# A change to a kernel

A Trainium2 kernel in raw Bass. Each change is traced through the code before it is run; then its result is given, and at the end why.

## The inputs

From the reference program:

~~~python
D_MODEL = 1024
BATCH = 1
SEQ = 256
DEPTH = 1
ATT_HEADS = 8
HEAD_DIM = 64
ATT_WIDTH = ATT_HEADS * HEAD_DIM
CONV_GROUPS = 8
CONV_WIDTH = D_MODEL - ATT_WIDTH
CONV_K = 3
FFN_CONV_K = 3
D_FF = 2816
Q_BLOCK = 128
RMS_EPS = 1e-6
IN_COLS = 3 * ATT_WIDTH + 3 * CONV_WIDTH + 2 * D_MODEL
IN_SPLITS = (ATT_WIDTH, 2 * ATT_WIDTH, 3 * ATT_WIDTH,
             3 * ATT_WIDTH + CONV_WIDTH, 3 * ATT_WIDTH + 2 * CONV_WIDTH,
             3 * ATT_WIDTH + 3 * CONV_WIDTH, 3 * ATT_WIDTH + 3 * CONV_WIDTH + D_MODEL)
GDN_HEADS = 8
GDN_DK = 128
GDN_DV = 128
GDN_CONV = 4
GDN_CHUNK = 64
FOX_HEADS = 8
FOX_DH = 128
FOX_BLOCK = 128
D_FF_2 = 4 * D_MODEL
EPS = 1e-6
GDN_QK_W = GDN_HEADS * GDN_DK
GDN_V_W = GDN_HEADS * GDN_DV
FOX_W = FOX_HEADS * FOX_DH
IN_SPLITS_2 = (GDN_QK_W, GDN_QK_W, GDN_V_W, GDN_V_W, GDN_HEADS, GDN_HEADS,
             FOX_W, FOX_W, FOX_W, FOX_HEADS, D_MODEL, D_MODEL)
N_IN = sum(IN_SPLITS_2)
_drawn_inputs = setup_inputs
def setup_inputs(seed=0):
    out = dict(first_inputs(seed))
    for name, value in second_inputs(seed + 1).items():
        if name != "x":
            out[name + "_2"] = value
    return out
def setup_inputs(seed=0):
    import zlib
    import numpy as np
    out = dict(_drawn_inputs(seed))
    spreads = {}
    factors = {'norm_mix_g_2': 7.848,
     'gdn_norm_g_2': 8.0,
     'fox_q_norm_g_2': 21.394,
     'fox_k_norm_g_2': 8.0,
     'norm_mlp_g_2': 16.811}
    for name, (base, spread) in spreads.items():
        noise = np.random.default_rng([zlib.crc32(name.encode()), seed]).standard_normal(out[name].shape)
        drawn = base * np.exp(spread * noise) if base else spread * noise
        out[name] = __import__('jax').numpy.asarray(drawn.astype(out[name].dtype))
    for name, factor in factors.items():
        out[name] = (out[name] * factor).astype(out[name].dtype)
    return out
~~~

## The kernel

This version passes the check below. Parts that the changes do not touch are left out, as marked.

~~~python
from contextlib import ExitStack
import concourse.bass as bass
from concourse import mybir
F32 = mybir.dt.float32
F32R = mybir.dt.float32r
ALU = mybir.AluOpType
ACT = mybir.ActivationFunctionType
AX = mybir.AxisListType.X
P = 128
T = 256
D = 1024
DC = D // P
NH = 8
# ... lines 14 to 33 left out
        self.sem, self.names = sem, names
    def __call__(self, name, n=0):
        return self.sem, n * len(self.names) + self.names.index(name) + 1
class Side:
    def __init__(self):
        self.now = []
    def add(self, work):
        self.now.append(work)
    def tick(self):
        for work in list(self.now):
            if next(work, self) is self:
                self.now.remove(work)
def decays_at(r):
    return 4 + 7 * r + 9 * (r == 3)
class Ticks:
    def __init__(self):
        self.now = 0
    def to(self, n):
        assert n >= self.now
        for _ in range(n - self.now):
# ... lines 54 to 69 stand in the diff
def two_blocks(nc, x, norm_mix_pre, w_in, conv_mix_w, w_att_branch, w_conv_branch, w_out, norm_mix_post,
               norm_ffn_pre, w_up, conv_ffn_w, w_down, norm_ffn_post, norm_mix_g_2, w_in_2, gdn_conv_w_2,
               gdn_a_log_2, gdn_dt_bias_2, gdn_norm_g_2, fox_q_norm_g_2, fox_k_norm_g_2, fox_f_bias_2,
               w_proj_gdn_2, w_proj_fox_2, w_out_2, norm_mlp_g_2, w_up_2, w_down_2, out):
    ctx = ExitStack()
    with ctx:
        base = 16640
        off = {"p": 0}
        def at(name, shape, o, dt=F32):
            return nc.alloc_sbuf_tensor_at(name, list(shape), dt, offset=base + int(o))
        def fixed(name, shape, dt=F32):
            n = 4
            for s in shape[1:]:
                n *= s
            t = at(name, shape, off["p"], dt)
            off["p"] += (n + 31) // 32 * 32
            return t
        def sem(name):
            return ctx.enter_context(nc.semaphore(name))
        def steps(name, *names):
            return Steps(sem(name), *names)
# ... lines 91 to 103 left out
        FG = fixed("fg", [P, 2, D])
        GP = fixed("gp", [P, D])
        ident = fixed("ident", [P, P])
# ... lines 107 to 158 left out
        gkq = reg("gkq", [P, 8, 2, T], 0)
# ... lines 160 to 168 left out
        CX = reg("CX", [NH, 2, T], 56.25)
        GR = reg("GR", [P, NH, T], 60, place=MOVES)
        CS = reg("CS", [P, NH, T], 68, place=MOVES)
        sums = nc.dram_tensor("sums", [2, NH, T], F32)
# ... lines 173 to 176 left out
        E0 = FG[:].rearrange("p a (h t) -> p (a h) t", t=T)
        E1 = GP[:].rearrange("p (h t) -> p h t", h=8)
        (G_g, G_beta, G_G, G_G2, G_cross, G_os, G_lf, G_sq, G_sk, G_D, G_Dd, G_rt) = (gv_[:, i, :, :] for i in range(12))
        G_gl, G_fac = G_os, G_lf
        last1 = reg("last1", [P, 8, 2, P], 24)
# ... lines 182 to 197 left out
        sgb = [reg(f"sgb{i}", [P, 2, T], 76 + 2 * i, place=MOVES) for i in range(2)]
        f2H = reg("f2H", [P, FC2, T], 0, F32R, place=STAYS)
        f2L = reg("f2L", [P, FC2, T], 32, F32R, place=STAYS)
        rr = [reg(f"rr{i}", [P, 2, T], 64 + 2 * i, place=STAYS) for i in range(3)]
        PS = [ctx.enter_context(nc.psum_tensor(f"ps{i}", [P, 512], F32)) for i in range(8)]
        def turn_of(n):
            return int(n > 0)
        def x2_part(t, a, h):
            return t[:, 4 * h:4 * h + 4, a * P:(a + 1) * P]
        def x2_ps(a, h):
            return PS[3 + 2 * a + h][:].rearrange("p (c t) -> p c t", c=4)
        def flat(ap):
            return ap.rearrange("p c t -> p (c t)")
        def mid(ap, n):
            return ap.unsqueeze(1).broadcast_to([ap.shape[0], n, ap.shape[1]])
        def last(ap, n):
            return ap.unsqueeze(2).broadcast_to([ap.shape[0], ap.shape[1], n])
# ... lines 215 to 220 stand in the diff
            return gv[:, j, a] if k == 2 else gkq[:, j, k, a]
        def heads4(ap):
            return ap.rearrange("p (h t) -> p h t", h=4)
        ld_x = [sem(f"ld_x{a}") for a in range(2)]
        ld_r, ld_rows, ld_hb, ld_gp, ld_gn, ld_gsw, stored = (
            sem(n) for n in ("ld_r", "ld_rows", "ld_hb", "ld_gp", "ld_gn", "ld_gsw", "stored"))
        N_ROWS = 14
        raw = [sem(f"raw_in{i}") for i in range(NRAW)]
        raw_rest = sem("raw_in_rest")
        hi = steps("w_hi", "half")
        lo = steps("w_lo", "half")
        lop = steps("w_lo_pool", "half")
        mm = steps("mm_end", "part")
        cst = steps("constants", "id0", "id", "np", "on", "tri0", "tri", "mka0", "mka1", "mka", "uf0", "uf", "ui0", "ui1", "ui", *(f"uv{k}" for k in range(6)),
                    "ul0", "ul", "ob0", "ob", "mk0", "mk1", "mk", "ml0",
                    *(f"ml{i}{k}" for i in range(2) for k in "abc"), "mlh", "m0", "m1", "m2", "pp")
        nsq = steps("norm_sq", "sq")
        nrs = steps("norm_rstd", "var", "pow")
        nsc = steps("norm_scaled", "lo", "up")
        ntr = steps("norm_turned", "turn")
# ... lines 241 to 255 left out
        cva = steps("conv_act", "cc", "y0", "y1", "hi")
# ... lines 257 to 266 left out
        fca = steps("up_conv_act", "y0", "y1")
# ... lines 268 to 274 left out
        spe = steps("small_pe", "proj", "turn", "cum", "gs")
        sdv = steps("small_dve", "gst", "gsl", "gsm", "x1", "mx1", "sp1", "na", "g", "mx2", "sp2", "x2", "mx3", "sp3", "lf", "c1", "c2",
# ... lines 277 to 283 left out
        fnsq = steps("fqk_sq", "sq")
        fnr = steps("fqk_sum", "red")
        fnd = steps("fqk_scaled", "s")
        fnp = [steps("fq_rstd", "a", "b", "c"), steps("fk_rstd", "a", "b")]
        fnt = steps("fqk_turned", "t")
        fnk = steps("fqk_done", "fin")
        fvv = steps("fv_kept", "v")
        fox_pe = [steps(f"fox_pe{i}", "s", "t", "o") for i in range(2)]
        fox_act = [steps(f"fox_act{i}", "x0", "x1", "n0", "n1", "sT", "oh") for i in range(2)]
        fox_dve = [steps(f"fox_dve{i}", "b0", "b1", "mask", "r0", "r1", "rec", "ol") for i in range(2)]
        sums_out, sums_in, gates_in = (sem(n) for n in ("sums_out", "sums_in", "gates_in"))
        gca = steps("gdn_conv_act", "y0", "y1")
        gcd = steps("gdn_conv_dve", "y10", "y20", "y30", "y11", "y21", "y31")
        gsl = steps("gdn_silu", "k", "q", "v")
        gnt = steps("gdn_turned", "t")
        gns = steps("gdn_squared", "s")
        gnr = steps("gdn_summed", "r")
# ... lines 301 to 307 stand in the diff
        b16 = steps("blocks_inverse", "m", "s")
        levels = range(len(LEVELS))
        ch_pe = [steps(f"chain_pe{i}", "tv", *(f"{k}{i}" for i in levels for k in ("t", "p", "y"))) for i in range(4)]
        ch_act = [steps(f"chain_act{i}", *(f"T{i}" for i in levels)) for i in range(4)]
        ch_dve = [steps(f"chain_dve{i}", "rv", *(f"{k}{i}" for i in levels for k in ("U", "Y"))) for i in range(4)]
        ch_start = [steps(f"chain_start{i}", "Y") for i in range(4)]
        so_pe = [steps(f"solve_pe{i}", "W0", "Z", "o0", "W1", "o1") for i in range(2)]
        so_act = [steps(f"solve_act{i}", "W0", "o0", "W1", "o1") for i in range(2)]
        so_dve = [steps(f"solve_dve{i}", "R1") for i in range(2)]
        onA = steps("o_sq", "sq")
        onD = steps("o_dve", "red", "s2", "os", "sc")
        onP = steps("o_pow", "fa")
        otp = steps("o_turned", "t")
        otd = steps("o_gated", "g", "lo")
        oth = steps("o_hi", "hi")
        gb = steps("gate_fox", "g")
        yb = steps("y_fox", "y")
# ... lines 325 to 502 left out
        def gpsimd(e):
# ... lines 504 to 519 left out
            def constants():
                memset(ident[:], 0.0)
                select(ident[:], ALU.not_equal, 1.0, 0, [[-1, P]], 1)
# ... lines 523 to 604 left out
            def decays():
                at = Ticks()
                for r in range(4):
                    yield from at.to(decays_at(r) + 5)
# ... lines 609 to 611 left out
                    signals(e.tensor_tensor(v, v, mid(UF[:], 4), ALU.mult), epl)
            def fox_norm(n):
                k, i, a = n // 4, n % 4, n % 2
                hs = slice(4 * (i // 2), 4 * (i // 2) + 4)
                sums, root = ((G_sq, G_sk)[k][:, a, hs], (G_D, G_Dd)[k][:, a, hs])
# ... lines 617 to 619 left out
                signals(e.tensor_scalar(sums, sums, 1.0 / 128, 1e-6, ALU.mult, ALU.add), fnp[k])
                in_turn()
                signals(e.tensor_tensor(root, sums, npow[:, 0:4], ALU.pow), fnp[k])
                if k == 0:
                    in_turn()
                    signals(e.tensor_scalar(root, root, 128 ** -0.5, None, ALU.mult), fnp[k])
            def gdn():
                at = Ticks()
                yield from at.to(8)
                for s in range(2):
                    e.wait_ge(*fox_dve[s]("ol", 3))
                in_turn()
                signals(e.memset(Y16[:], 0.0), b16p)
                in_turn()
                signals(e.memset(Y16[:].rearrange("p i j -> p (i j)")[:, 0::17], 1.0), b16p)
                yield from at.to(squares_at(3) + 4)
                e.wait_ge(*gnd("e"))
# ... lines 637 to 645 stand in the diff
                e.wait_ge(*onD("os", a))
                in_turn()
                signals(e.tensor_tensor(G_fac[:, a, :], G_os[:, a, :], npow[:, 0:8], ALU.pow), onP)
            constants()
            for a in range(2):
                rstd(nrs, a, ss[:, a:a + 1], nsq("sq", a))
            low(0)
            side.add(late_constants())
            for u in range(AHEAD1[0]):
                unit(u)
            low(BEHIND1[0])
            for a in range(2):
                post_rstd(0, a)
                e.wait_ge(*px("x", a))
                rstd(nrs, a, ss[:, a:a + 1], nsq("sq", 2 + a))
            for i in range(2, FC1):
                unit(U_UP + i)
# ... lines 663 to 698 left out
        def vector(e):
# ... lines 700 to 799 left out
            def conv_mix(i):
# ... lines 801 to 804 left out
                for j in range(2):
                    e.wait_ge(*cva(f"y{j}", i))
                    mac(cvy[:, j, 1:T], pp[:, j, 0:T - 1], wc(j, 1), cvy[:, j, 1:T]).then_inc(cvd.sem)
                    e.wait_ge(*cvd(f"y1{j}", i))
# ... lines 809 to 821 left out
            def up_conv(v, every=2):
                i = v // 2
                ps, dst, cbase = main_ps(U_UP + v), (ya, yg)[v % 2][i % 2], (CG["cfa"], CG["cfg"])[v % 2]
                for j in range(2):
                    for d in (1, 2):
                        c = cbase + FC1 * (2 - d) + 2 * i + j
                        e.wait_ge(*(fca("y1", v) if d == 1 else fcd(f"y1{j}", v)))
# ... lines 829 to 839 left out
            def small():
# ... lines 841 to 845 left out
                e.wait_ge(*spe("turn"))
# ... lines 847 to 854 left out
                e.tensor_tensor(G_g, gsm[:, :, 0:8], mid(hb[:, 0, :], 2), ALU.add).then_inc(sdv.sem)
# ... lines 856 to 862 left out
                e.tensor_tensor(G_g, G_G, mid(hb[:, 1, :], 2), ALU.mult).then_inc(sdv.sem)
# ... lines 864 to 867 left out
                e.tensor_tensor(gsm[:, :, 16:24], gsm[:, :, 16:24], mid(hb[:, 2, :], 2), ALU.add).then_inc(sdv.sem)
# ... lines 869 to 876 left out
                copy(CX[:, 1, :], PS[4][0:NH, 256:512]).then_inc(sdv.sem)
                e.tensor_scalar(CX[:, 0, :], PS[4][0:NH, 0:256], -1.0, None, ALU.mult).then_inc(sdv.sem)
# ... lines 879 to 881 left out
            def decays():
                at = Ticks()
                for r in range(4):
                    yield from at.to(decays_at(r))
# ... lines 886 to 894 left out
            def fox_norm(n):
                k, i, a = n // 4, n % 4, n % 2
                hs = slice(4 * (i // 2), 4 * (i // 2) + 4)
                sums, root = ((G_sq, G_sk)[k][:, a, hs], (G_D, G_Dd)[k][:, a, hs])
# ... lines 899 to 907 left out
            def fox_attention(s):
# ... lines 909 to 914 left out
                for i in range(4):
# ... lines 916 to 920 left out
                    for n, (u, v) in enumerate(halves):
                        e.scalar_tensor_tensor(sc[:, u:v], S[:, u:v], G_D[:, n, h:h + 1], CS[:, h, 0:v - u], ALU.mult, ALU.add
# ... lines 923 to 929 left out
                    e.wait_ge(*fox_act[s]("x1", i))
# ... lines 931 to 935 left out
            def gdn_conv(v):
                ps = main_ps(U_GK + v)
                c0 = CG["gdn"] + 8 * (1, 0, 2)[v // 4] + 2 * (v % 4)
                for j in range(2):
                    for d in (1, 2, 3):
                        c = c0 + j + 24 * (3 - d)
                        dst = half_of(v // 4, slice(d, T), 2 * (v % 4) + j)
                        e.wait_ge(*(gca("y1", v) if d == 1 else gcd(f"y{d - 1}{j}", v)))
                        mac(dst, ps[:, j * 256:j * 256 + T - d], COLS[:, c:c + 1], dst).then_inc(gcd.sem)
                    yield from pause(2)
            def gdn():
                at = Ticks()
                def summed(r):
                    a, hsl = r % 4 // 2, slice(4 * (r % 2), 4 * (r % 2) + 4)
                    e.wait_ge(*gns("s", r))
                    e.tensor_reduce(G_sk[:, a, hsl], sq_of(r), AX, ALU.add).then_inc(gnr.sem)
                for r in range(4):
                    yield from at.to(squares_at(r) + 2)
                    summed(r)
                e.wait_ge(*gnr("r", 3))
                e.tensor_scalar(G_sk, G_sk, 1e-6, None, ALU.add).then_inc(gnd.sem)
                e.wait_ge(*gnd("e"))
                e.reciprocal(G_D, G_sk).then_inc(gnd.sem)
                e.wait_ge(*gnd("i"))
                e.tensor_tensor(G_D, G_D, G_beta, ALU.mult).then_inc(gnd.sem)
# ... lines 961 to 973 stand in the diff
                for m in range(15):
                    n, k = m + 1, 15 - m
                    t = T16[:, 0:n * k].rearrange("p (i j) -> p i j", i=n)
                    v = Y16[:, 0:n, n:16]
                    if m:
                        e.wait_ge(*b16("s", m - 1))
                    e.tensor_tensor(t, Y16[:, 0:n, m:n].broadcast_to([P, n, k]), U16[:, m:n, n:16].broadcast_to([P, n, k]), ALU.mult
                                    ).then_inc(b16.sem)
                    e.wait_ge(*b16("m", m))
                    e.tensor_tensor(v, v, t, ALU.subtract).then_inc(b16.sem)
                    if m % 2:
                        yield from at.to(INVERT + (m + 1) // 2)
                for c in range(4):
                    a, g = c // 2, c % 2
                    yield from at.to(START_Y + c)
                    e.wait_ge(inverses_in, 16)
                    e.wait_ge(*cst("m2"))
                    e.tensor_tensor(Yt[:, a, 4 * g:4 * g + 4, :].rearrange("p h (n j) -> p h n j", j=16),
                                    Yc[:, 8 * a + 4 * g:8 * a + 4 * g + 4, :].unsqueeze(2).broadcast_to([P, 4, 8, 16]),
                                    mid(M16[:], 4).rearrange("p h (n j) -> p h n j", j=16), ALU.mult).then_inc(ch_start[c].sem)
            def turned_v(c):
                a, g = c // 2, c % 2
                at = Ticks()
                yield from at.to(turn_v_at(c) + 2)
# ... lines 998 to 1001 left out
            def chain(c):
                a, g = c // 2, c % 2
                Y, Z = (v[:, a, 4 * g:4 * g + 4, :] for v in (Yt, Tm))
                B4 = heads4(PS[3 + c][:])
                own = PS[3 + c][:, 0:256].rearrange("p (h j) -> p h j", h=4)
                pe, me = ch_pe[c], ch_dve[c]
                at = Ticks()
                for i in levels:
                    yield from at.to(level_at(c, i) + 4)
                    e.wait_ge(*pe(f"p{i}"))
                    if i < LAST:
                        e.tensor_tensor(Z[:, :, LO_], own, mid(ML[:, i, 0:64], 4), ALU.mult).then_inc(me.sem)
                    else:
                        e.tensor_scalar(Z[UP_, :, LO_], B4[UP_, :, LO_], -1.0, None, ALU.mult).then_inc(me.sem)
                    yield from at.to(level_at(c, i) + 7)
                    e.wait_ge(*pe(f"y{i}"))
                    if i < LAST:
                        e.tensor_tensor(Y[LO_, :, LO_], Y[LO_, :, LO_], own[LO_], ALU.add)
                        e.tensor_tensor(Y[UP_, :, UP_], Y[UP_, :, UP_], own[UP_], ALU.add).then_inc(me.sem)
                    else:
# ... lines 1022 to 1035 stand in the diff
                os_, s2 = G_os[:, a, :], G_sq[:, a, :]
                e.wait_ge(*onA("sq", a))
                e.tensor_reduce(os_, Tm[:, a], AX, ALU.add).then_inc(onD.sem)
                e.tensor_scalar(s2, s2, 1e-6, 128e-6, ALU.add, ALU.mult).then_inc(onD.sem)
                e.wait_ge(*onD("s2", a))
                e.scalar_tensor_tensor(os_, os_, 1.0 / 128, s2, ALU.mult, ALU.add).then_inc(onD.sem)
                yield from pause(4)
                e.wait_ge(*onP("fa", a))
                e.tensor_tensor(oSv[:, a, :, :], oSv[:, a, :, :], last(G_fac[:, a, :], P), ALU.mult).then_inc(onD.sem)
            def o_turn():
                tmps = Tm[:, 0].rearrange("p h d -> p (h d)")
                for i in range(4):
                    tmp = tmps[:, (i % 2) * 512:(i % 2) * 512 + 512]
                    sl = slice(2 * i, 2 * i + 2)
                    e.wait_ge(*otp("t", i))
                    e.wait_ge(*gzs("g", i))
                    if i >= 2:
                        e.wait_ge(*oth("hi", i - 2))
# ... lines 1054 to 1264 left out
        def scalar(e):
# ... lines 1266 to 1311 left out
            def x_high(n, gcol, g):
                e.wait_ge(*ntr("turn", 4 * turn_of(n) + g))
# ... lines 1314 to 1365 left out
            def small():
                yield from pause(5)
                tmp, tmp2, tmp3 = (stt2[:, k:k + 2, :] for k in (0, 2, 4))
                e.wait_ge(*sdv("x1"))
# ... lines 1370 to 1397 left out
            def decays():
                e.wait_ge(*sdv("GG"))
                at = Ticks()
                for r in range(4):
                    yield from at.to(decays_at(r) + 3)
                    v = e_of(r)
                    e.wait_ge(*edv("d", r))
                    if r >= 2:
                        for j in range(4):
                            h = 4 * (r % 2) + j
                            for n in range(2):
                                k = e.activation(E0[:, h, P + 64 * n:P + 64 * n + 64],
# ... lines 1410 to 1459 left out
                e.activation(dst, dst, ACT.Silu).then_inc(gsl.sem)
            def gdn():
                at = Ticks()
                for r in range(8):
                    yield from at.to(squares_at(r) + 1)
                    e.wait_ge(*gnt("t", r))
                    if r >= 4:
                        e.wait_ge(*gnr("r", r - 4))
                    else:
                        for s in range(2):
                            e.wait_ge(*fox_dve[s]("ol", 3))
                    if r < 4:
                        e.activation(sq_of(r), heads4(PS[3 + r % 5][:]), ACT.Square).then_inc(gns.sem)
                    else:
                        for j in range(4):
                            h = 4 * (r % 2) + j
                            k = e.activation(sq_of(r)[:, j, :], PS[3 + r % 5][:, j * P:(j + 1) * P], ACT.Square,
# ... lines 1477 to 1483 stand in the diff
                e.wait_ge(blocks_out, 32)
                for s in range(2):
                    e.wait_ge(*fox_dve[s]("ol", 3))
                e.dma_start(U16[:], blocks[:].rearrange("a s t -> (a s t)").rearrange("(p x) -> p x", p=P)[:, 0:16 * P].rearrange(
                    "p (i t) -> p i t", t=P)[:, :, 0:16]).then_inc(blocks_in, 16)
                yield from at.to(INVERSES_OUT)
                e.wait_ge(*b16("s", 14))
                e.dma_start(inverses[:], Y16[:].rearrange("p i j -> p (i j)")).then_inc(inverses_out, 16)
                yield from at.to(INVERSES_IN)
                e.wait_ge(inverses_out, 16)
                e.dma_start(Yc[:], inverses[:].rearrange("p x -> (p x)").rearrange("(a s j) -> s a j", s=P, j=16)
                            ).then_inc(inverses_in, 16)
            def chain(c):
                a, g = c // 2, c % 2
                Z = Tm[:, a, 4 * g:4 * g + 4, :]
                at = Ticks()
                for i in levels:
                    yield from at.to(level_at(c, i) + 1)
                    e.wait_ge(*ch_pe[c](f"t{i}"))
                    q = slice(0, P) if i < LAST else LO_
                    copy(Z[q, :, q], heads4(PS[3 + c][:])[q, :, q]).then_inc(ch_act[c].sem)
            def solve(g):
                hsl = slice(4 * g, 4 * g + 4)
# ... lines 1507 to 1513 stand in the diff
                        copy(gv[:, hsl, a * P:(a + 1) * P], heads4(PS[3 + 2 * a + g][:])).then_inc(me.sem)
                    else:
                        copy(oSv[:, a, hsl, :], heads4(PS[3 + g][:])).then_inc(me.sem)
                        if g:
                            side.add(o_norm(a))
            def o_norm(a):
                yield from pause((3, 1)[a])
                for g in range(2):
                    e.wait_ge(*so_act[g](f"o{a}"))
                e.activation(Tm[:, a], oSv[:, a, :, :], ACT.Square).then_inc(onA.sem)
            def o_turn():
                tmps = Tm[:, 0].rearrange("p h d -> p (h d)")
                for i in range(4):
                    yield from pause(2)
                    e.wait_ge(*otd("g", i))
                    copy(flat(oaH[:, 2 * i:2 * i + 2, :]), tmps[:, (i % 2) * 512:(i % 2) * 512 + 512]).then_inc(oth.sem)
                    yield
# ... lines 1531 to 1695 left out
            def gdn_begins():
                silu(gkq[:, :, 0, :], 3)
                silu(gkq[:, :, 1, :], 7)
# ... lines 1699 to 1757 left out
        def tensor(e):
            side = Side()
            def turn(o, i):
                return e.transpose(o, i, ident[:])
            def mul(o, l, r, start=True, stop=True):
                return e.matmul(o, l, r, start=start, stop=stop, skip_group_check=True)
            def unit(u, xh, xl, x_hi=None, x_lo=None, fresh=False, by_parts=False, from_norm=False, at=None, begins=None):
                _, kc, mode, bank, k0, first, done = units[u]
# ... lines 1766 to 1784 left out
                for n, (c, q, j) in enumerate(order):
                    o = main_ps(u, c) if mode == "A" else main_ps(u)[:, c * 256:(c + 1) * 256]
                    use = bank + c if mode == "A" else bank
# ... lines 1788 to 1812 left out
            def part(u, a, xh, xl, x_hi, x_lo, at=None, begins=None):
                _, kc, _, bank, k0, first, done = units[u]
# ... lines 1815 to 1818 left out
                for n, (q, j) in enumerate(order):
                    if first and n == 0:
                        e.wait_ge(*frees[bank + a - MAIN])
# ... lines 1822 to 1855 left out
                    if (q, j) == (7, 1):
                        k.then_inc(mm.sem)
                    if n % 6 == 5:
                        side.tick()
                        if n // 6 + 1 == at:
                            begins()
            def first_up_turn(a):
                e.wait_ge(*upk("k", a))
                for j in range(2):
                    if a == 0:
                        e.wait_ge(*frees[units[U_UP + j][3] - MAIN])
                    for c in range(2):
                        k = turn(main_ps(U_UP + j)[:, c * 256 + a * P:c * 256 + (a + 1) * P],
                                 XS[:, a, j * 256 + c * P:j * 256 + (c + 1) * P])
                if a:
                    k.then_inc(upt.sem)
            def warm(n):
# ... lines 1873 to 1879 stand in the diff
                        b, j = 3 + c // 2, c % 2
                        if c in (0, 4):
                            e.wait_ge(*nsc(("lo", "up")[c // 4], 2 * n + a))
                        k = turn(PS[b][:, j * 256 + a * P:j * 256 + (a + 1) * P], XS[:, a, c * P:(c + 1) * P])
                        if a and j:
                            k.then_inc(ntr.sem)
            def x2_turn(n, a, h):
                e.wait_ge(*nsc(("lo", "up")[h], 2 * n + a))
                for c in range(4):
                    k = turn(x2_ps(a, h)[:, c, :], XS[:, a, (4 * h + c) * P:(4 * h + c + 1) * P])
                k.then_inc(x2t.sem)
            def x2_hi(n, a, q):
                return x2h("hi", 4 * (n - 1) + 2 * a + q // 4)
            def x2_lo(n, a, q):
                return x2l("lo", 4 * (n - 1) + 2 * a + q // 4)
            def x2_of():
                return (lambda a, q: x2_hi(2, a, q)), (lambda a, q: x2_lo(2, a, q))
            def turns_of_out2(i, a):
                e.wait_ge(*w2s("s", 2 * i + a))
                for c in range(4 * i, 4 * i + 4):
                    k = turn(PS[3 + c // 2][:, (c % 2) * 256 + a * P:(c % 2) * 256 + (a + 1) * P], XS[:, a, c * P:(c + 1) * P])
# ... lines 1901 to 1910 left out
            def rest_of_gains():
# ... lines 1912 to 1914 left out
                for src, n, c in ((R1, 47, 0), (R2, 66, 47), (R3, 66, 113), (R4, 96, 179)):
                    k = e.transpose(PS[7][:, c:c + n], src[0:n, :], ident[0:n, 0:n])
                k.then_inc(gn.sem)
                settle(6)
            def attention():
# ... lines 1920 to 1932 left out
                for i in range(4):
# ... lines 1934 to 1937 left out
                    for s in range(2):
                        C = PS[4 + 2 * s]
                        for n, sp_ in enumerate((spH, spL)):
                            mul(C[:, 0:384], TRI[:], sp_[:, s, :], n == 0, False)
                            k = mul(C[:, 128:256], ones[:], sp_[:, s, 256:384], False, n == 1)
# ... lines 1943 to 1950 left out
                    for s in range(2):
                        O, h = PS[7][64 * s:64 * s + 64, :], s + 2 * i
                        mul(O[:, 0:256], vS[:, 0, h * 64:(h + 1) * 64], d[:, s, 0:256], True, False)
                        k = mul(O[:, 128:256], vS[:, 1, h * 64:(h + 1) * 64], d[:, s, 256:384], False, True)
# ... lines 1955 to 1957 left out
            def small():
# ... lines 1959 to 1969 left out
                for a in range(2):
                    k = e.transpose(ps[:, 256 + 48 * a:304 + 48 * a], gst[:, a * P:(a + 1) * P], ident[0:48, 0:48])
# ... lines 1972 to 1975 left out
                mul(ps4[0:NH, 0:128], G_lf[:, 0, :], UF[:], True, True)
                mul(ps4[0:NH, 128:256], G_lf[:, 0, :], ones[:].bitcast(F32), True, False)
                mul(ps4[0:NH, 128:256], G_lf[:, 1, :], UF[:], False, True)
                for a in range(2):
                    k = mul(ps4[0:NH, 256 + a * P:256 + (a + 1) * P], G_g[:, a, :], UI[:])
# ... lines 1981 to 1985 left out
                mul(ps5[:, 0:16], UI[:], gg)
                mul(ps5[:, 16:32], UV[:], gg)
                mul(ps5[:, 32:40], UL[:], G_g[:, 0, :])
                mul(ps5[:, 40:48], UL[:], G_g[:, 0, :], True, False)
                mul(ps5[:, 40:48], ONE0[:], G_g[:, 1, :], False, True).then_inc(spe.sem)
            def fox_norm(n):
# ... lines 1992 to 1996 left out
                for j in range(4):
                    h = 4 * (i // 2) + j
                    t = turn(PS[6 + n % 2][:, j * P:(j + 1) * P], (fqm, fkm)[k][:, a, h * P:(h + 1) * P])
                t.then_inc(fnt.sem)
            def fox_attention(s):
# ... lines 2002 to 2004 left out
                for i in range(4):
# ... lines 2006 to 2011 left out
                    mul(S[:, 0:128], fqT[:, h, 0:128], fkT[:, h, 0, :])
                    mul(S[:, 128:384].rearrange("p (a d) -> p a d", a=2), fqT[:, h, 128:256], fkT[:, h]).then_inc(me.sem)
                    if s:
                        settle(7)
                    yield from pause(15)
                    e.wait_ge(*ac("n1", i))
                    for n in range(3):
                        k = turn(S[:, n * P:(n + 1) * P], sc[:, n * P:(n + 1) * P])
# ... lines 2020 to 2022 left out
                    e.wait_ge(*fvv("v", 2 * (h // 4) + 1))
                    if i:
                        e.wait_ge(*dv("ol", i - 1))
                    mul(O[:, 0:256], fvm[:, 0, h * P:(h + 1) * P], sT[s][:, 0:256], True, False)
                    mul(O[:, 128:256], fvm[:, 1, h * P:(h + 1) * P], sT[s][:, 256:384], False, True).then_inc(me.sem)
                    yield from pause(3)
            def gdn():
                at = Ticks()
                for r in range(8):
                    yield from at.to(squares_at(r))
                    a, g = r % 4 // 2, r % 2
                    e.wait_ge(*gsl(("k", "q")[r // 4]))
                    if r >= 5:
                        e.wait_ge(*gns("s", r - 5))
                    else:
                        for s in range(2):
                            e.wait_ge(*fox_dve[s]("ol", 3))
# ... lines 2040 to 2068 stand in the diff
                o = [PS[3 + c][:, j * P:(j + 1) * P] for j in range(4)]
                own = [PS[3 + c][:, j * 64:(j + 1) * 64] for j in range(4)]
                AT = [last1[:, h, 0, :] if a else gkq[:, h, 0, 0:P] for h in hs]
                Y, Z = ([v[:, a, h, :] for h in hs] for v in (Yt, Tm))
                me, ac, dv = ch_pe[c], ch_act[c], ch_dve[c]
                def products(i, l, r):
                    for j in range(4):
                        if i < LAST:
                            for q in (LO_, UP_):
                                k = e.matmul(own[j][q], l[j][q, q if r is Z else LO_], r[j][q, q], start=True, stop=True)
                        elif r is Z:
                            k = e.matmul(o[j][UP_, LO_], l[j][LO_, UP_], r[j][LO_, LO_], start=True, stop=True)
                        else:
                            k = e.matmul(o[j][LO_, UP_], l[j][UP_, LO_], r[j][UP_, UP_], start=True, stop=True)
                    k.then_inc(me.sem)
                at = Ticks()
                for i in levels:
                    yield from at.to(level_at(c, i))
# ... lines 2087 to 2091 left out
                    for j in range(4):
                        if i < LAST:
                            k = turn(o[j], Y[j])
                        else:
                            k = e.transpose(o[j][LO_, LO_], Y[j][LO_, LO_], ident[LO_, LO_])
                    k.then_inc(me.sem)
                    yield from at.to(level_at(c, i) + 3)
                    e.wait_ge(*ac(f"T{i}"))
                    products(i, AT, Z)
                    yield from at.to(level_at(c, i) + 6)
                    e.wait_ge(*dv(f"U{i}"))
                    products(i, Z, Y)
            def solve(g):
                hs = range(4 * g, 4 * g + 4)
                me, ac, dv = so_pe[g], so_act[g], so_dve[g]
                at = Ticks()
                def products(b, *pairs):
                    for j, h in enumerate(hs):
                        for n, (l, r) in enumerate(pairs):
                            k = mul(PS[b][:, j * P:(j + 1) * P], l(h), r(h), n == 0, n == len(pairs) - 1)
# ... lines 2112 to 2133 stand in the diff
                    for j in range(2):
# ... lines 2135 to 2140 stand in the diff
            e.wait_ge(ld_r, 16)
            e.transpose(PS[7][:, 0:8], R1[0:8, :], ident[0:8, 0:8]).then_inc(gn.sem)
            norm(0)
            side.add(rest_of_gains())
            for i in range(4):
                unit(U_QK + i, XH, XL, **(x_of(0) if i == 0 else {}))
            for u in range(U_V, U_CV):
                unit(u, XH, XL)
            side.add(attention())
            for u in range(U_CV, U_GC):
                unit(u, XH, XL)
            for i in range(4):
                unit(U_GC + 2 * i, XH, XL)
                unit(U_GC + 2 * i + 1, ycH, ycL, lambda q: cva("hi", q // 2), lambda q: cvd("lo", q // 2))
            for i in range(4):
                unit(U_GA + i, XH, XL)
            for i in range(4):
                unit(U_YA + i, oH, oL, lambda q: att_act("oh", q), lambda q: att_low("ol", q))
# ... lines 2159 to 2198 left out
                    side.add(turned_v(c))
                for c in range(4):
                    side.add(chain(c))
                for g in range(2):
                    side.add(solve(g))
            for u in range(U_FV, U_GB):
                unit(u, XH, XL, at=6 if u == U_GK + 8 else None, begins=gdn_begins)
            for i in range(4):
                unit(U_GB + 2 * i, XH, XL)
                unit(U_GB + 2 * i + 1, obH, obL, lambda q: fox_act[q % 2]("oh", q // 2), lambda q: fox_dve[q % 2]("ol", q // 2))
            for u in range(U_GZ, U_YG):
                unit(u, XH, XL, at=5 if u == U_G2 + 1 else None, begins=lambda: side.add(o_turn()))
            for i in range(4):
                unit(U_YG + i, oaH, oaL, lambda q: oth("hi", q // 2), lambda q: otd("lo", q // 2))
            for i in range(4):
                unit(U_WO2 + i, mH, mL, lambda q: ygh("hi", q // 2), lambda q: ygd("lo", q // 2), fresh=i < 2)
                if i % 2:
# ... lines 2216 to 2221 stand in the diff
        block.sync(sync)
        block.scalar(scalar)
        block.vector(vector)
        block.gpsimd(gpsimd)
        block.tensor(tensor)
_INS = ["x", "norm_mix_pre", "w_in", "conv_mix_w", "w_att_branch", "w_conv_branch", "w_out", "norm_mix_post",
        "norm_ffn_pre", "w_up", "conv_ffn_w", "w_down", "norm_ffn_post", "norm_mix_g_2", "w_in_2", "gdn_conv_w_2",
        "gdn_a_log_2", "gdn_dt_bias_2", "gdn_norm_g_2", "fox_q_norm_g_2", "fox_k_norm_g_2", "fox_f_bias_2",
        "w_proj_gdn_2", "w_proj_fox_2", "w_out_2", "norm_mlp_g_2", "w_up_2", "w_down_2"]
def kernel(**inputs):
    import numpy as _np
    import concourse.bacc as _bacc
    from concourse.bass_utils import run_bass_kernel_spmd as _run
    nc = _bacc.Bacc("TRN2", target_bir_lowering=False, num_devices=1)
    arrays, args = {}, []
    for name in _INS:
        a = _np.ascontiguousarray(inputs[name])
# ... lines 2239 to 2244 left out
~~~

## The check

Each version is built for the chip and then run in the instruction-level simulator with its race detector on. The run must end, and the outputs must be finite and agree with the reference within bounds. A version can fail by a data race, a semaphore race, a deadlock, NaN or inf, wrong values, a read of memory that it has not written, or a refusal by the build. The simulator fills memory that was never written with NaN and refuses most reads of bytes that still belong to an earlier tile.

## Change 1, to the kernel above

~~~diff
--- before.py
+++ after.py
@@ -54,16 +54,15 @@
             yield
         self.now = n
 def squares_at(r):
-    return (9, 11, 14, 18)[r // 2]
+    return (9, 9, 14, 18)[r // 2]
 def head_at(h):
-    return 21 + h + h // 2
+    return 21 + 3 * (h // 2)
 BLOCKS_OUT, BLOCKS_IN, INVERT, INVERSES_OUT, INVERSES_IN, START_Y = 33, 40, 47, 55, 59, 65
 def turn_v_at(c):
-    return 54 + 4 * (c // 2)
+    return 54
 def level_at(c, i):
     return 75 + 9 * i
-def solve_at(g):
-    return 106 + 2 * g
+SOLVE = 105
 def pause(n):
     for _ in range(n):
         yield
@@ -215,6 +214,8 @@
         def e_of(r):
             hs = slice(4 * (r % 2), 4 * (r % 2) + 4)
             return E1[:, hs, :] if r >= 2 else E0[:, hs, 0:P]
+        def last_ps(h):
+            return PS[7][:, h % 2 * T:h % 2 * T + T].rearrange("p (k t) -> p k t", k=2)
         def sq_of(r):
             return Tm[:, r % 4 // 2, 4 * (r % 2):4 * (r % 2) + 4, :]
         def half_of(k, a, j):
@@ -301,7 +302,7 @@
         gnd = steps("gdn_scale", "e", "i", "D")
         gnp = steps("gdn_root", "rt")
         gkk = steps("gdn_products", "p")
-        gat = steps("gdn_decayed", "x", "y")
+        gat = steps("gdn_decayed", "x0", "x1", "y0", "y1")
         blocks_out, blocks_in, inverses_out, inverses_in = (
             sem(n) for n in ("blocks_out", "blocks_in", "inverses_out", "inverses_in"))
         b16p = steps("blocks_start", "z", "i")
@@ -637,9 +638,9 @@
                 in_turn()
                 signals(e.tensor_tensor(G_rt.rearrange("p a h -> p (a h)"), G_sk.rearrange("p a h -> p (a h)"), ppow[:], ALU.pow),
                         gnp)
-                yield from at.to(solve_at(1) + 5)
+                yield from at.to(SOLVE + 6)
                 side.add(o_norm(0))
-                yield from at.to(solve_at(1) + 11)
+                yield from at.to(SOLVE + 14)
                 side.add(o_norm(1))
             def o_norm(a):
                 yield from pause(4)
@@ -961,13 +962,15 @@
                 e.wait_ge(*gnd("D"))
                 e.wait_ge(*ecr("c", 1))
                 e.wait_ge(*epl("E", 3))
-                for h in range(NH):
-                    yield from at.to(max(head_at(h) + 1, squares_at(7) + 3))
-                    e.wait_ge(*gkk("p", h))
-                    e.scalar_tensor_tensor(gkq[:, h], PS[3 + h % 3][:].rearrange("p (k t) -> p k t", k=2), G_D[:, 0, h:h + 1],
-                                           mid(E0[:, h, :], 2), ALU.mult, ALU.mult).then_inc(gat.sem)
-                    e.scalar_tensor_tensor(last1[:, h], PS[6 + h % 2][:, 0:T].rearrange("p (k t) -> p k t", k=2), G_D[:, 1, h:h + 1],
-                                           mid(E1[:, h, :], 2), ALU.mult, ALU.mult).then_inc(gat.sem)
+                for i in range(NH // 2):
+                    yield from at.to(max(head_at(2 * i) + 1, squares_at(7) + 3))
+                    e.wait_ge(*gkk("p", i))
+                    for h in (2 * i, 2 * i + 1):
+                        e.scalar_tensor_tensor(gkq[:, h], PS[3 + h % 4][:].rearrange("p (k t) -> p k t", k=2), G_D[:, 0, h:h + 1],
+                                               mid(E0[:, h, :], 2), ALU.mult, ALU.mult).then_inc(gat.sem)
+                    for h in (2 * i, 2 * i + 1):
+                        e.scalar_tensor_tensor(last1[:, h], last_ps(h), G_D[:, 1, h:h + 1], mid(E1[:, h, :], 2), ALU.mult, ALU.mult
+                                               ).then_inc(gat.sem)
                 yield from at.to(INVERT)
                 e.wait_ge(blocks_in, 16)
                 e.wait_ge(*b16p("i"))
@@ -1022,14 +1025,14 @@
                         e.tensor_tensor(Y[LO_, :, UP_], Y[LO_, :, UP_], B4[LO_, :, UP_], ALU.add).then_inc(me.sem)
             def solve(g):
                 at = Ticks()
-                yield from at.to(solve_at(g) + 4)
+                yield from at.to(SOLVE + 5)
                 rest = gv[:, 4 * g:4 * g + 4, P:T]
                 e.wait_ge(*so_pe[g]("Z"))
                 e.tensor_tensor(rest, rest, heads4(PS[5 + g][:]), ALU.subtract).then_inc(so_dve[g].sem)
                 if g:
-                    yield from at.to(solve_at(g) + 5)
+                    yield from at.to(SOLVE + 6)
                     side.add(o_norm(0))
-                    yield from at.to(solve_at(g) + 11)
+                    yield from at.to(SOLVE + 14)
                     side.add(o_norm(1))
             def o_norm(a):
                 yield from pause((4, 2)[a])
@@ -1477,7 +1480,7 @@
                                              accum_out=G_sq[:, r % 4 // 2, h:h + 1])
                         k.then_inc(gns.sem)
                 yield from at.to(BLOCKS_OUT)
-                e.wait_ge(*gat("y", NH - 1))
+                e.wait_ge(*gat("y1", NH // 2 - 1))
                 for a, src in enumerate((gkq[:, :, 0, 0:P], last1[:, :, 0, :])):
                     e.dma_start(blocks[8 * a:8 * a + 8, 0:P, :].rearrange("h s t -> s h t"), src).then_inc(blocks_out, 16)
                 yield from at.to(BLOCKS_IN)
@@ -1507,7 +1510,7 @@
                 pe, me = so_pe[g], so_act[g]
                 at = Ticks()
                 for k, step in enumerate(("W0", "o0", "W1", "o1")):
-                    yield from at.to(solve_at(g) + (1, 5, 7, 10)[k])
+                    yield from at.to(SOLVE + (1, 5, 9, 13)[k])
                     a = k // 2
                     e.wait_ge(*pe(step))
                     if step in ("W0", "W1"):
@@ -1873,7 +1876,7 @@
                 for _ in range(n):
                     mul(PS[7][:, 0:P], ident[:], ident[:])
             def settle(bank):
-                turn(PS[bank][:, 0:P], ident[:])
+                mul(PS[bank][:, 0:P], ident[0:64, :], ident[0:64, :])
             def norm(n):
                 for a in range(2):
                     for c in range(8):
@@ -2040,29 +2043,30 @@
                     for j in range(4):
                         k = turn(PS[3 + r % 5][:, j * P:(j + 1) * P], gkq[:, 4 * g + j, r // 4, a * P:(a + 1) * P])
                     k.then_inc(gnt.sem)
-                for h in range(NH):
-                    yield from at.to(head_at(h))
-                    if h >= 3:
-                        e.wait_ge(*gat("x", h - 3))
-                    else:
-                        e.wait_ge(*gns("s", 5 + h))
-                    if h >= 2:
-                        e.wait_ge(*gat("y", h - 2))
-                    e.matmul(PS[3 + h % 3][:], gkq[:, h, 0, 0:P], gkq[:, h].rearrange("p k t -> p (k t)"), start=True, stop=True)
-                    e.matmul(PS[6 + h % 2][:, 0:T].rearrange("p (k t) -> p k t", k=2), gkq[:, h, 0, P:T], gkq[:, h, :, P:T], start=True,
-                             stop=True).then_inc(gkk.sem)
-                yield
-                e.wait_ge(*gat("x", 5))
-                settle(5)
+                for i in range(NH // 2):
+                    yield from at.to(head_at(2 * i))
+                    for h in (2 * i, 2 * i + 1):
+                        if h >= 4:
+                            e.wait_ge(*gat(f"x{h % 2}", i - 2))
+                        else:
+                            e.wait_ge(*gns("s", (5, 6, 7, 7)[h]))
+                        e.matmul(PS[3 + h % 4][:], gkq[:, h, 0, 0:P], gkq[:, h].rearrange("p k t -> p (k t)"), start=True, stop=True)
+                    if i:
+                        e.wait_ge(*gat("y1", i - 1))
+                    for h in (2 * i, 2 * i + 1):
+                        k = e.matmul(last_ps(h), gkq[:, h, 0, P:T], gkq[:, h, :, P:T], start=True, stop=True)
+                    k.then_inc(gkk.sem)
             def turned_v(c):
                 a, g = c // 2, c % 2
                 at = Ticks()
                 yield from at.to(turn_v_at(c))
                 e.wait_ge(*gsl("v"))
-                e.wait_ge(*gat("y", NH - 1))
+                e.wait_ge(*gat("y1", NH // 2 - 1))
                 for j in range(4):
                     k = turn(PS[3 + c][:, j * P:(j + 1) * P], gv[:, 4 * g + j, a * P:(a + 1) * P])
                 k.then_inc(ch_pe[c].sem)
+                if c == 3:
+                    settle(7)
             def chain(c):
                 a, g = c // 2, c % 2
                 hs = range(4 * g, 4 * g + 4)
@@ -2112,22 +2116,21 @@
                     k.then_inc(me.sem)
                 def w(a):
                     return lambda h: gv[:, h, a * P:(a + 1) * P]
-                yield from at.to(solve_at(g))
+                yield from at.to(SOLVE)
                 for n in (g, g + 2):
                     e.wait_ge(*ch_dve[n]("Y2"))
                 products(3 + g, (lambda h: Yt[:, 0, h, :], w(0)))
-                yield from at.to(solve_at(g) + 3)
+                yield from at.to(SOLVE + 4)
                 e.wait_ge(*ac("W0"))
                 products(5 + g, (lambda h: gkq[:, h, 0, P:T], w(0)))
                 products(3 + g, (lambda h: gkq[:, h, 1, 0:P], w(0)))
-                yield from at.to(solve_at(g) + 6)
+                yield from at.to(SOLVE + 8)
                 e.wait_ge(*dv("R1"))
                 products(5 + g, (lambda h: Yt[:, 1, h, :], w(1)))
-                yield from at.to(solve_at(g) + 9)
+                yield from at.to(SOLVE + 12)
                 e.wait_ge(*ac("W1"))
                 products(3 + g, (lambda h: gkq[:, h, 1, P:T], w(0)), (lambda h: last1[:, h, 1, :], w(1)))
-                if g:
-                    settle(7)
+                settle(7)
             def o_turn():
                 e.wait_ge(*onD("sc", 1))
                 for i in range(4):
@@ -2135,6 +2138,7 @@
                         for a in range(2):
                             k = turn(PS[3 + i][:, j * 256 + a * P:j * 256 + (a + 1) * P], oSv[:, a, 2 * i + j, :])
                     k.then_inc(otp.sem)
+                settle(7)
                 yield
             e.wait_ge(*cst("id"))
             warm(WARM)
@@ -2216,6 +2220,8 @@
                     side.add(out2_turned(i // 2))
             for i in range(FC2 // 2):
                 unit(U_UP2 + i, XH, XL, **(x_of(3) if i == 0 else {}))
+                if i == 0:
+                    settle(7)
             for u in range(U_DN2, NU):
                 unit(u, f2H, f2L, lambda q: u2a("h", q // 2), lambda q: u2d("lo", q // 2))
         block = ctx.enter_context(nc.Block())
~~~

### Trace

1. Hunks in order.
- Schedule: ticks of `squares_at`, `head_at` (21, 21, 24, 24, ...), `turn_v_at`; `solve_at` becomes `SOLVE`.
- `last_ps(h)`: PS[7], columns 0:256 or 256:512.
- `gat` gets four names per trip, x0, x1, y0, y1.
- GpSimd, vector, scalar: `o_norm` and `solve` ticks move.
- Vector `gdn`: four trips of two heads, reading PS[3 + h%4] and PS[7].
- Scalar and `turned_v`: `gat("y", 7)` becomes `gat("y1", 3)`.
- `settle`: a 64-row matmul of `ident` in place of a transpose.
- Tensor `gdn`: paired heads, new waits; the final `gat("x", 5)` wait and `settle(5)` go.
- New `settle(7)` in `turned_v(3)`, in `solve` for both g, in `o_turn`, and after unit U_UP2.

2. Counts. `gat(name, n)` = 4n + index + 1. Vector increments in the order x0, x1, y0, y1 per trip, 16 in all; `gat("y1", 3)` = 16, the old `gat("y", 7)` = 16. `gkk` is incremented once per trip, on the last matmul; vector waits for i + 1. The Trainium skill (TensorE: Matmul & The Clock Gate) states that matmuls complete in program order, so one increment covers four matmuls. The counts agree.

3. Banks 3 to 6 against the squares. The turns use PS[3 + r%5]: r = 0..7 gives banks 3, 4, 5, 6, 7, 3, 4, 5. Scalar reads them and increments `gns`.
- h = 0, bank 3: last reader r = 5, wait `gns("s", 5)` = 6.
- h = 1, bank 4: r = 6, wait 7.
- h = 2, bank 5: r = 7, wait 8.
- h = 3, bank 6: r = 3, covered by wait 8.
- Trip 0, bank 7: last reader r = 4, value 5, below the 6 already waited for.
- h = 4, 5 (banks 3, 4): `gat("x0", 0)` = 1, `gat("x1", 0)` = 2; h = 6, 7 (banks 5, 6): values 5 and 6. These are the reads of heads h − 4.
All closed by the quoted waits.

4. Bank 7 inside the loop. Does the second `start=True` matmul spoil the first? The Trainium skill (PSUM — Partial Sum Buffer) says the first-matmul flag clears bits, not data; neither group accumulates later, so columns 0:256 survive. Each output is 128 partitions × 256 fp32 inside one bank. Trip i waits `gat("y1", i - 1)` = 4, 8, 12 before writing, after both reads of the previous trip. While vector reads bank 7 in trip i − 1, tensor writes only banks 3 to 6 of the other pair. No collision.

5. `gkq[:, h]` is overwritten by vector after `gkk("p", i)`, which follows all tensor reads of heads 2i and 2i + 1. Other heads are disjoint bytes. Closed.

6. Emission order and deadlock. Turns at ticks 9, 9, 9, 9, 14, 14, 18, 18. Tensor r ≥ 5 waits `gns("s", r - 5)`; scalar r waits `gnt("t", r)` and `gnr("r", r - 4)`; vector `summed(r)` all at tick 11. The chain runs forward in r. Vector head trips stand at ticks 22, 25, 28, 31, tensor at 21, 24, 27, 30; scalar's last square stands at tick 19. `turned_v` at 54 for all c follows the head loop. Solve: tensor at 105, 109, 113, 117; scalar at 106, 110, 114, 118; vector at 110; `level_at(c, 2) + 7` = 100 lies before. Each wait meets a producer at an earlier tick of the other engine. How main-stream units interleave with ticks is left out.

7. Solve for both g at the same ticks. g = 0 uses banks 3, 5, g = 1 banks 4, 6, and `Y2` waits for chains g and g + 2 free exactly these. W1 into bank 5 + g follows `dv("R1")`; o0 into 3 + g follows `ac("W0")`. o1 into bank 3 + g waits `ac("W1")` = 3, above `o0` = 2. Vector `o_norm(0)` is added at 111 and pauses 4; scalar adds it at 110 and pauses 3, after `o0` of both g, before or beside W1 at 114, and its waits are on scalar's own earlier increments. `Ticks.to` stays monotone: vector 110, 111, 119; GpSimd 111, 119. No cycle.

8. New `settle` operands. `ident[0:64, :]` as both operands: 64 rows, 128 columns, fp32 from SBUF at partition 0, output 128 × 128 fp32 in PSUM. `ident` is written in `constants` and tensor waits `cst("id")` before `warm`. Legal. It sets `start=True` on the bank, which clears bits only; whether an open group sits in bank 6 or 7 at the older calls in `rest_of_gains` and `fox_attention` depends on lines left out.

9. `settle` uses rows 0 to 63, a half-array row tile, where the old transpose used all 128. The Trainium skill (PSUM — Partial Sum Buffer) warns that writes of different row tiles of one tiling mode into one bank × quadrant collide. Neighbours: before `settle(7)` in `turned_v(3)` stand transposes into bank 6; after it come chain transposes into bank 3. In `solve`, `settle(7)` of g = 0 and g = 1 share one row tile and are separated by products into bank 4. No upper-half row tile writes bank 7 in the printed lines; the chain's `LO_`/`UP_` products go to banks 3 to 6, in different quadrants, unchanged.

10. Added writes to PS[7][:, 0:128] against readers.
- `turned_v(3)`: `e.wait_ge(*gat("y1", NH // 2 - 1))` = 16 stands before, so vector's last read of bank 7 is complete. The previous tensor write to those bytes (head 6) completed before `gkk` = 4.
- `solve`, `o_turn`: no printed reader of bank 7 exists after that point in the GDN phase; the previous writer is an earlier `settle` on the same engine, in program order.
- After U_UP2: banks 3 to 6 hold the turns of norm 3 (`3 + c // 2`). Which banks `main_ps` takes, and whether bank 7 has a reader here, is left out.

11. Removed: `gat("x", 5)` and `settle(5)`. The wait guarded only that write. The next printed writers of banks 3 to 6 are the turns of `turned_v`, behind value 16. No increment hung on the removed transpose.

12. All four `turned_v` at tick 54 write banks 3, 4, 5, 6, one each, and increment their own `ch_pe[c]`. The vector side follows `turn_v_at(c) + 2` = 56 and its body is left out; `gdn` on vector then waits `inverses_in` at 65, later.

13. Weighing. No printed count, bank or wait fails. The riskiest new accesses are the shared bank 7 of `last_ps`, closed by `gat("y1", i - 1)`, and `settle(7)` in `turned_v(3)`, closed by `gat("y1", 3)`. The residual risk lies in `settle(7)` after U_UP2 and the older `settle` calls, whose neighbours are not printed. The forecast is a pass.

Verdict before the run: it passes the check (chance of passing: 77 in 100).

### Result

The version passed the check.

## Why change 1 passed

A near version failed with a data race:

~~~text
PsumBankConflict: PSUM bank conflict (core 0): DVE READ(ps7) and the earlier PE WRITE(ps7) both use PSUM bank 7, partitions 0-31, and nothing orders them: the earlier instruction is PE instruction #3648 and engine DVE is only synchronized with PE instructions through #3646.
Prior Instruction I-8596 :  PE Matmult out=[dt.float32@ps7_set+256:[[512, 128], [1, 256]]] in=[dt.float32@gkq_124_set+640:[[4096, 128], [256, 2], [1, 128]], dt.float32@gkq_124_set+640:[[4096, 128], [1, 128]]] start_tensor_calc=True stop_tensor_calc=True tile_size=(128, 128) tile_position=(0, 0)  update:S[gdn_products]++1
[cut]
~~~

From that version to this one (the hunks that bear on the fault; 2 others are left out):

~~~diff
--- before.py
+++ after.py
@@ -215,4 +215,6 @@
             hs = slice(4 * (r % 2), 4 * (r % 2) + 4)
             return E1[:, hs, :] if r >= 2 else E0[:, hs, 0:P]
+        def last_ps(h):
+            return PS[7][:, h % 2 * T:h % 2 * T + T].rearrange("p (k t) -> p k t", k=2)
         def sq_of(r):
             return Tm[:, r % 4 // 2, 4 * (r % 2):4 * (r % 2) + 4, :]
@@ -301,5 +303,5 @@
         gnp = steps("gdn_root", "rt")
         gkk = steps("gdn_products", "p")
-        gat = steps("gdn_decayed", "x", "y")
+        gat = steps("gdn_decayed", "x0", "x1", "y0", "y1")
         blocks_out, blocks_in, inverses_out, inverses_in = (
             sem(n) for n in ("blocks_out", "blocks_in", "inverses_out", "inverses_in"))
@@ -961,11 +963,13 @@
                 e.wait_ge(*ecr("c", 1))
                 e.wait_ge(*epl("E", 3))
-                for h in range(NH):
-                    yield from at.to(max(head_at(h) + 1, squares_at(7) + 3))
-                    e.wait_ge(*gkk("p", h))
-                    e.scalar_tensor_tensor(gkq[:, h], PS[3 + h % 4][:].rearrange("p (k t) -> p k t", k=2), G_D[:, 0, h:h + 1],
-                                           mid(E0[:, h, :], 2), ALU.mult, ALU.mult).then_inc(gat.sem)
-                    e.scalar_tensor_tensor(last1[:, h], PS[7][:, h % 2 * T:h % 2 * T + T].rearrange("p (k t) -> p k t", k=2), G_D[:, 1, h:h + 1],
-                                           mid(E1[:, h, :], 2), ALU.mult, ALU.mult).then_inc(gat.sem)
+                for i in range(NH // 2):
+                    yield from at.to(max(head_at(2 * i) + 1, squares_at(7) + 3))
+                    e.wait_ge(*gkk("p", i))
+                    for h in (2 * i, 2 * i + 1):
+                        e.scalar_tensor_tensor(gkq[:, h], PS[3 + h % 4][:].rearrange("p (k t) -> p k t", k=2), G_D[:, 0, h:h + 1],
+                                               mid(E0[:, h, :], 2), ALU.mult, ALU.mult).then_inc(gat.sem)
+                    for h in (2 * i, 2 * i + 1):
+                        e.scalar_tensor_tensor(last1[:, h], last_ps(h), G_D[:, 1, h:h + 1], mid(E1[:, h, :], 2), ALU.mult, ALU.mult
+                                               ).then_inc(gat.sem)
                 yield from at.to(INVERT)
                 e.wait_ge(blocks_in, 16)
@@ -2040,15 +2044,17 @@
                         k = turn(PS[3 + r % 5][:, j * P:(j + 1) * P], gkq[:, 4 * g + j, r // 4, a * P:(a + 1) * P])
                     k.then_inc(gnt.sem)
-                for h in range(NH):
-                    yield from at.to(head_at(h))
-                    if h >= 4:
-                        e.wait_ge(*gat("x", h - 4))
-                    else:
-                        e.wait_ge(*gns("s", (5, 6, 7, 7)[h]))
-                    if h >= 2:
-                        e.wait_ge(*gat("y", h - 2))
-                    e.matmul(PS[3 + h % 4][:], gkq[:, h, 0, 0:P], gkq[:, h].rearrange("p k t -> p (k t)"), start=True, stop=True)
-                    e.matmul(PS[7][:, h % 2 * T:h % 2 * T + T].rearrange("p (k t) -> p k t", k=2), gkq[:, h, 0, P:T], gkq[:, h, :, P:T], start=True,
-                             stop=True).then_inc(gkk.sem)
+                for i in range(NH // 2):
+                    yield from at.to(head_at(2 * i))
+                    for h in (2 * i, 2 * i + 1):
+                        if h >= 4:
+                            e.wait_ge(*gat(f"x{h % 2}", i - 2))
+                        else:
+                            e.wait_ge(*gns("s", (5, 6, 7, 7)[h]))
+                        e.matmul(PS[3 + h % 4][:], gkq[:, h, 0, 0:P], gkq[:, h].rearrange("p k t -> p (k t)"), start=True, stop=True)
+                    if i:
+                        e.wait_ge(*gat("y1", i - 1))
+                    for h in (2 * i, 2 * i + 1):
+                        k = e.matmul(last_ps(h), gkq[:, h, 0, P:T], gkq[:, h, :, P:T], start=True, stop=True)
+                    k.then_inc(gkk.sem)
             def turned_v(c):
                 a, g = c // 2, c % 2
~~~

The easiest place to break was PS[7], which the change makes both heads of a pair share through `last_ps(h)`. The rule comes from the Trainium skill (PSUM — Partial Sum Buffer): two engines on one bank × quadrant collide even at different addresses, so the guard goes by bank.

Two lines keep it. `k.then_inc(gkk.sem)` stands after both `last_ps` matmuls, so `e.wait_ge(*gkk("p", i))` holds vector back until columns 0:256 and 256:512 are both written. `e.wait_ge(*gat("y1", i - 1))`, values 4, 8, 12, holds the next pair's writes until both reads are done.

The near version signalled `gkk` per head. After `gkk("p", h)` vector read one half of PS[7], while tensor wrote the other half for head h + 1 behind only `gat("y", h - 2)`, which for that head covers head h − 1; for head 1, `if h >= 2` skips even that wait. The message shows this: a DVE read of ps7 and PE write #3648 at `ps7_set+256`, with DVE synchronized through #3646. The write is head 1's (the operand offset 640 = 512 + 128). The reader's line is cut, but from `gkk("p", 1)` on vector is ordered after that write, which leaves head 0's read.

The passing kernel was protected by `PS[6 + h % 2]`, a different bank for neighbouring heads. The simulator pass settles nothing about the chip; not run there.

The trace in hindsight. Step 4 decided it, with the counts of step 2: one `gkk` increment per pair and waits 4, 8, 12 on `gat`.

Step 4 holds for the head loop: "tensor writes only banks 3 to 6 of the other pair" is true of the printed lines, and after the last trip `turned_v` waits for value 16; the banks of the main-stream units in between are not printed. Step 10 is unproven, not false, in "the previous writer is an earlier `settle`": it holds for the printed lines, and the units between are not printed.

Steps 6, 8, 10 and 12 rested on left-out lines. The pass settles, for the simulator, the interleaving, `settle(7)` after U_UP2 and `settle` at the older calls.

To carry over. When a change packs two results into one PSUM bank on the same quadrants, check that the reader's wait covers every write to that bank in the trip that does not itself wait for the read, and that the next write waits for every read of the bank, not only of its own columns.
